# Conv-branch activation tiles shared with the normalised mixer outputs for channel groups 4 and 5

A Trainium2 kernel in Tile, reviewed for correctness before it was run.

## The reference

~~~python
import math
import jax, jax.numpy as jnp
from jax import lax
import numpy as np
D_MODEL = 1024
BATCH = 1
SEQ = 512
DEPTH = 2
N_META = 16
Q_BLOCK = 128
GROUP_HEAD_DIM = 64
D_MIX = D_MODEL
ATTN_HEADS = 8
ATTN_HEAD_DIM = 64
D_ATTN = ATTN_HEADS * ATTN_HEAD_DIM
D_CONV = D_MIX // 4
D_SC = D_MIX - D_ATTN - D_CONV
CONV_KERNEL = 31
SC_KERNEL = 3
D_FF = 2816
FFN_KERNEL = 3
RMS_EPS = 1e-6
LN_EPS = 1e-5
IN_SPLITS = (D_ATTN, D_ATTN, D_ATTN, ATTN_HEADS,
             D_CONV, D_CONV,
             D_SC, D_SC, D_SC)
D_IN = sum(IN_SPLITS)
NEG_INF = -1e30
kernel_name = "hymba_style_fox_conformer_shortconv_hybrid"
def rms_norm(x, g):
    xf = x.astype(jnp.float32)
    y = xf * lax.rsqrt(jnp.mean(xf * xf, axis=-1, keepdims=True) + RMS_EPS)
    return (y * g.astype(jnp.float32)).astype(x.dtype)
def head_rms_norm(y, g):
    b, l, d = y.shape
    yf = y.astype(jnp.float32).reshape(b, l, d // GROUP_HEAD_DIM, GROUP_HEAD_DIM)
    yf = yf * lax.rsqrt(jnp.mean(yf * yf, axis=-1, keepdims=True) + RMS_EPS)
    return (yf.reshape(b, l, d) * g.astype(jnp.float32)).astype(y.dtype)
def layer_norm(x, g, b):
    xf = x.astype(jnp.float32)
    mu = jnp.mean(xf, axis=-1, keepdims=True)
    var = jnp.mean(jnp.square(xf - mu), axis=-1, keepdims=True)
    y = (xf - mu) * lax.rsqrt(var + LN_EPS)
    return (y * g.astype(jnp.float32) + b.astype(jnp.float32)).astype(x.dtype)
def causal_depthwise_conv(x, w):
    k, c = w.shape
    return lax.conv_general_dilated(
        x, w[:, None, :].astype(x.dtype), window_strides=(1,),
        padding=[(k - 1, 0)], dimension_numbers=("NWC", "WIO", "NWC"),
        feature_group_count=c)
def forgetting_attention(q, k, v, log_f):
    L = q.shape[1]
    scale = ATTN_HEAD_DIM ** -0.5
    F = jnp.cumsum(log_f, axis=1).transpose(0, 2, 1)
    def attend(start, end):
        qb = q[:, start:end]
        s = jnp.einsum("bqhd,bkhd->bhqk", qb, k[:, :end],
                       preferred_element_type=jnp.float32) * scale
        s = s + F[:, :, start:end, None] - F[:, :, None, :end]
        mask = jnp.arange(start, end)[:, None] >= jnp.arange(end)[None, :]
        s = jnp.where(mask, s, NEG_INF)
        p = jax.nn.softmax(s, axis=-1)
        return jnp.einsum("bhqk,bkhd->bqhd", p.astype(v.dtype), v[:, :end])
    outs = [attend(0, N_META)]
    for i in range((L - N_META) // Q_BLOCK):
        start = N_META + i * Q_BLOCK
        outs.append(attend(start, start + Q_BLOCK))
    return jnp.concatenate(outs, axis=1)
def mixer_sublayer(h, pre_g, post_g, w_in, b_forget, a_dw_w, a_dw_b, a_ln_g,
                   a_ln_b, a_pw_w, sc_conv_w, head_g, w_out):
    bsz, L, _ = h.shape
    u = rms_norm(h, pre_g)
    z = jnp.einsum("bld,de->ble", u, w_in)
    idx = np.cumsum(IN_SPLITS)[:-1].tolist()
    q, k, v, f_logit, a_val, a_gate, sc_b, sc_c, sc_x = jnp.split(z, idx, axis=-1)
    log_f = jax.nn.log_sigmoid((f_logit + b_forget).astype(jnp.float32))
    hs = (bsz, L, ATTN_HEADS, ATTN_HEAD_DIM)
    y_attn = forgetting_attention(q.reshape(hs), k.reshape(hs), v.reshape(hs), log_f)
    y_attn = y_attn.reshape(bsz, L, D_ATTN)
    a = a_val * jax.nn.sigmoid(a_gate)
    a = causal_depthwise_conv(a, a_dw_w) + a_dw_b
    a = jax.nn.silu(layer_norm(a, a_ln_g, a_ln_b))
    y_conv = jnp.einsum("blc,ce->ble", a, a_pw_w)
    y_sc = sc_b * causal_depthwise_conv(sc_c * sc_x, sc_conv_w)
    y = jnp.concatenate([y_attn, y_conv, y_sc], axis=-1)
    y = jnp.einsum("ble,ed->bld", head_rms_norm(y, head_g), w_out)
    return h + rms_norm(y, post_g)
def ffn_sublayer(h, pre_g, post_g, w_up, conv_w, w_down):
    u = rms_norm(h, pre_g)
    z = jnp.einsum("bld,df->blf", u, w_up)
    z = causal_depthwise_conv(z, conv_w)
    g, up = jnp.split(z, 2, axis=-1)
    y = jnp.einsum("blf,fd->bld", jax.nn.silu(g) * up, w_down)
    return h + rms_norm(y, post_g)
def setup_inputs(seed: int = 0) -> dict:
    key = jax.random.key(seed)
    ks = jax.random.split(key, 20)
    f32 = jnp.float32
    def nrm(k, shape, scale):
        return jax.random.normal(k, shape, f32) * scale
    def gain(k, shape):
        return 1.0 + 0.05 * jax.random.normal(k, shape, f32)
    x = jax.random.normal(ks[0], (BATCH, SEQ, D_MODEL), f32)
    meta_tokens = nrm(ks[1], (N_META, D_MODEL), 1.0)
    col_scale = np.ones((D_IN,), np.float32)
    f0 = 3 * D_ATTN
    col_scale[f0:f0 + ATTN_HEADS] = 0.1
    w_in = nrm(ks[2], (DEPTH, D_MODEL, D_IN), D_MODEL ** -0.5) * jnp.asarray(col_scale)
    b_forget = jax.random.uniform(ks[3], (DEPTH, ATTN_HEADS), f32, 3.0, 6.0)
    return {
        "x": x,
        "meta_tokens": meta_tokens,
        "mix_pre_g": gain(ks[4], (DEPTH, D_MODEL)),
        "mix_post_g": gain(ks[5], (DEPTH, D_MODEL)),
        "w_in": w_in,
        "b_forget": b_forget,
        "a_dw_w": nrm(ks[6], (DEPTH, CONV_KERNEL, D_CONV), CONV_KERNEL ** -0.5),
        "a_dw_b": nrm(ks[7], (DEPTH, D_CONV), 0.02),
        "a_ln_g": gain(ks[8], (DEPTH, D_CONV)),
        "a_ln_b": nrm(ks[9], (DEPTH, D_CONV), 0.02),
        "a_pw_w": nrm(ks[10], (DEPTH, D_CONV, D_CONV), D_CONV ** -0.5),
        "sc_conv_w": nrm(ks[11], (DEPTH, SC_KERNEL, D_SC), SC_KERNEL ** -0.5),
        "head_g": gain(ks[12], (DEPTH, D_MIX)),
        "w_out": nrm(ks[13], (DEPTH, D_MIX, D_MODEL), D_MIX ** -0.5),
        "ffn_pre_g": gain(ks[14], (DEPTH, D_MODEL)),
        "ffn_post_g": gain(ks[15], (DEPTH, D_MODEL)),
        "ffn_w_up": nrm(ks[16], (DEPTH, D_MODEL, 2 * D_FF), D_MODEL ** -0.5),
        "ffn_conv_w": nrm(ks[17], (DEPTH, FFN_KERNEL, 2 * D_FF), FFN_KERNEL ** -0.5),
        "ffn_w_down": nrm(ks[18], (DEPTH, D_FF, D_MODEL), D_FF ** -0.5),
    }
def reference(x, meta_tokens, mix_pre_g, mix_post_g, w_in, b_forget, a_dw_w,
              a_dw_b, a_ln_g, a_ln_b, a_pw_w, sc_conv_w, head_g, w_out,
              ffn_pre_g, ffn_post_g, ffn_w_up, ffn_conv_w, ffn_w_down):
    bsz = x.shape[0]
    meta = jnp.broadcast_to(meta_tokens[None].astype(x.dtype), (bsz, N_META, x.shape[-1]))
    h = jnp.concatenate([meta, x], axis=1)
    for l in range(DEPTH):
        h = mixer_sublayer(h, mix_pre_g[l], mix_post_g[l], w_in[l], b_forget[l],
                           a_dw_w[l], a_dw_b[l], a_ln_g[l], a_ln_b[l], a_pw_w[l],
                           sc_conv_w[l], head_g[l], w_out[l])
        h = ffn_sublayer(h, ffn_pre_g[l], ffn_post_g[l], ffn_w_up[l],
                         ffn_conv_w[l], ffn_w_down[l])
    return h[:, N_META:]
_drawn_inputs = setup_inputs
def setup_inputs(seed=0):
    import zlib
    import numpy as np
    out = dict(_drawn_inputs(seed))
    spreads = {}
    factors = {'a_ln_b': 4.381}
    for name, (base, spread) in spreads.items():
        noise = np.random.default_rng([zlib.crc32(name.encode()), seed]).standard_normal(out[name].shape)
        drawn = base * np.exp(spread * noise) if base else spread * noise
        out[name] = __import__('jax').numpy.asarray(drawn.astype(out[name].dtype))
    for name, factor in factors.items():
        out[name] = (out[name] * factor).astype(out[name].dtype)
    return out
~~~

## The kernel before

This version deadlocked:

~~~text
DeadlockException: Deadlock detected!
Tile raw_316_2856 (needed by I-2857, InstDMACopy from kernel.py::460) is waiting for a slot of tag 'raw' of pool 'wp' (bufs=3); all of that tag's slots are held by raw_258_2319, raw_272_2473, raw_308_2793.
Tile yhi4_280_2577 (needed by I-2651, InstTensorCopy from kernel.py::894) is waiting for a slot of tag 'yhi4' of pool 'yg' (bufs=1); all of that tag's slots are held by yhi4_242_2228.
If the tiles on a line above must be live at the same time, raise bufs= for their tag or give some of them another tag.
  line 1690, in kernel: with tile.TileContext(nc, schedule_with_timeline_sim=True) as tc:
~~~

Parts that the change does not touch are left out, as marked.

~~~python
from collections import deque
from contextlib import ExitStack
import concourse.bass as bass
import concourse.tile as tile
from concourse import mybir
from concourse._compat import with_exitstack
from concourse.masks import make_identity, make_upper_triangular
F32 = mybir.dt.float32
F32R = mybir.dt.float32r
BF16 = mybir.dt.bfloat16
AF = mybir.ActivationFunctionType
ALU = mybir.AluOpType
P = 128
D = 1024
KD = D // P
L = 528
N_META = 16
H = L // 2
DEPTH = 2
HEADS = 8
DH = 64
CK = 31
DFF = 2816
NF = DFF // P
PARTS = (8, 7, 7)
AHEAD = 2
CHUNK = 1056
WCHUNK = 1024
WIDE = 5
SPLIT = {"w_out": 4, "ffn_w_down": 6}
FIRST = {"w_out": 4, "ffn_w_down": 6}
RMS_EPS = 1e-6
LN_EPS = 1e-5
NEG = -1e30
APART = 2
NRS, NCS, APS = 1, 4, 0
GA = True
WP = 0
YE = YF = 9; YM = 4
WE = 0.5
NPT = 3
LATE = 6
WARM, WARM_US = 20, 5.6
GP_DMA = 0.75
_COLS = {}
# ... lines 46 to 51 left out
NPV = _n
NGAIN = _COLS["a_ln_b"]
C_Q, C_K, C_V, C_F, C_AV, C_AG, C_SB, C_SC, C_SX = 0, 512, 1024, 1536, 1544, 1800, 2056, 2312, 2568
# ... lines 55 to 98 left out
SC_COL = {"sc_c": C_SC, "sc_x": C_SX, "sc_b": C_SB}
# ... lines 100 to 148 left out
class Flow:
    HOP = 0.06
# ... lines 151 to 245 left out
def tile_hybrid_trunk(ctx: ExitStack, tc: tile.TileContext, xT, wflat, pv_d, out):
    nc = tc.nc
    PSUM = bass.MemoryType.PSUM
    uid = [0]
    def T(pool, shape, dt, tag, bufs=None):
        uid[0] += 1
        kw = {} if bufs is None else {"bufs": bufs}
        return pool.tile(list(shape), dt, tag=tag, name=f"{tag}_{uid[0]}", **kw)
    const = ctx.enter_context(tc.tile_pool(name="const", bufs=1))
    keep = ctx.enter_context(tc.tile_pool(name="keep", bufs=1))
    wp = ctx.enter_context(tc.tile_pool(name="wp", bufs=3))
    PE, ACT = mybir.EngineType.PE, mybir.EngineType.Activation
    DVE, POOL = mybir.EngineType.DVE, mybir.EngineType.Pool
    psum = T(ctx.enter_context(tc.tile_pool(name="psum", bufs=1, space=PSUM)), [P, 8, 512], F32, "psum")
    pring = [None]
    PAIRS = (0, 5)
# ... lines 262 to 303 left out
    EXPSET = "natural_log_exp_and_others"
# ... lines 305 to 317 left out
    dram = ctx.enter_context(tc.tile_pool(name="dram", bufs=1, space=bass.MemoryType.DRAM))
# ... lines 319 to 702 left out
    QB = [(0, N_META)] + [(N_META + P * i, P) for i in range(4)]
# ... lines 704 to 732 left out
    def mixer(l, ypool, first, close_first, spans, front, rz0_at):
# ... lines 734 to 739 left out
        if not begun_front:
            front = Front(ms.enter_context(tc.tile_pool(name=f"mq{l}", bufs=1, reuse_waits="tile")), first)
        mq = front.pool
        mp = ms.enter_context(tc.tile_pool(name=f"mp{l}", bufs=1, reuse_waits="tile"))
# ... lines 744 to 760 left out
                    last[j] = dve(stt_us(L), lambda j=j, i=i: tap(j, i), last[j], prio=4 if i < CK - LATE else 0.5)
            taps.extend(last)
        def renorm(k):
            c = half_sl(0)
            hi, lo = uhi[:, k:k + 2, c], ulo[:, k:k + 2, c]
            box, slot = {}, Slot()
            def whole():
                box["t"] = two(T(mp, [P, L], F32, "yta", 2))
                nc.vector.tensor_add(box["t"], hi.bitcast(F32), lo.bitcast(F32))
            reads = [first.tok[0, i] for i in range(FIRST["ffn_w_down"])]
            d = dve(dve_us(2 * H), whole, *reads, prio=1, takes=[(un, slot)])
            d = dve(dve_us(2 * H), lambda: nc.vector.tensor_mul(
                box["t"], box["t"], rz0.unsqueeze(1).to_broadcast([P, 2, H])), d, rz0_at[0], prio=1)
            a = act(act_us(2 * H), lambda: nc.scalar.copy(hi, box["t"]), d, prio=1)
            d = dve(dve_us(2 * H), lambda: nc.vector.tensor_sub(lo, box["t"], hi.bitcast(F32)), a, prio=1)
            slot.close(d)
            renormed.append(d)
        un, renormed = Ring(2), []
        def firsts():
            for j in range(2):
                if j:
                    yield [gated_at[0, j]]
                yield from first.steps(1, (True if j else None, 2 * j, 2 * j + 1))
                gated(1, j, first.tok[1, 2 * j + 1])
            conv_taps()
            yield [gated_at[1, 0]]
            yield from first.steps(1, (True, 4, 5))
        if not begun_front:
            for j in range(2):
                gated(0, j, first.tok[0, 2 * j + 1], rz0, rz0_at[0])
            for k in range(0, KD, 2):
                renorm(k)
        flow.thread(firsts())
        flow.run(lambda: not flow.threads)
        sc, sc_at = {}, {}
        def sc_c(j):
            t = sc[j] = T(mq, [P, L], F32, "sccx")
            def use(hf, ps, tok, rz=None):
                c = half_sl(hf)
                if rz is not None:
                    e = dve(dve_us(H), lambda: nc.vector.tensor_mul(t[:, c], ps, rz), tok, prio=0)
                    sc_at[j, "c", hf] = dve(dve_us(H), lambda: nc.vector.tensor_mul(t[:, c], t[:, c], rz), e, prio=0)
                    return [e]
                sc_at[j, "c", hf] = act(act_us(H), lambda: nc.scalar.copy(t[:, c], ps), tok)
                return [sc_at[j, "c", hf]]
            return use
        def sc_x(j):
            t = sc[j]
            cx = T(mq, [P, L + 2], F32, "cxp")
            nc.gpsimd.memset(cx[:, :2], 0.0)
            got = []
            def shift(i):
                if i == 2:
                    nc.vector.tensor_scalar(t, in0=cx[:, 2:], scalar1=col("sc_w", 3 * j + 2), scalar2=None, op0=ALU.mult)
                else:
                    nc.vector.scalar_tensor_tensor(t, in0=cx[:, i:i + L], scalar=col("sc_w", 3 * j + i), in1=t,
                                                   op0=ALU.mult, op1=ALU.add)
            def use(hf, ps, tok, rz=None):
                c = half_sl(hf)
                got.append(dve(dve_us(H), lambda: nc.vector.tensor_mul(cx[:, 2 + H * hf:2 + H * (hf + 1)], ps, t[:, c]),
                               tok, sc_at[j, "c", hf], prio=0))
                if hf:
                    d = got
                    for i in (2, 0, 1):
                        d = [dve(stt_us(L), lambda i=i: shift(i), *d, prio=3)]
                    sc_at[j, "x"] = d[0]
                return [got[-1]]
            return use
        def sc_b(j):
            t = sc[j]
            def use(hf, ps, tok):
                c = half_sl(hf)
                d = dve(dve_us(H), lambda: nc.vector.tensor_mul(t[:, c], ps, t[:, c]), tok, sc_at[j, "x"], prio=0)
                sc_at[j, "b", hf] = d
                if hf:
                    flow.thread(sc_norm(j), True)
                return [d]
            return use
        evacs = []
        for i, make in ((4, sc_c), (5, sc_x)):
            use = make(0)
            for hf in range(2):
                evacs += use(hf, first.ps[hf, i], first.tok[hf, 5], rz0 if hf == 0 else None)
        flow.run(lambda: all(t.time is not None for t in evacs + renormed + list(gated_at.values())))
        close_first()
        ap = ms.enter_context(tc.tile_pool(name=f"ap{l}", bufs=1, side="right", reuse_waits="tile"))
        banks = {"mm": Ring((0, 1)), "s1": Ring((3, 4)), "st": Ring((5, 6)), "acc": Ring((2, 7))}
        rings = {"p": Ring(NPT), "rs": Ring(2)}
        def bank(kind):
            slot = yield from flow.grab(banks[kind])
            return psum[:, slot.buf], slot
        def proj(use):
            blk = yield from flow_w()
            w = blk.w
            for hf in range(2):
                d, slot = yield from bank("mm")
                d = d[:, :H]
                for k in range(KD):
                    mm3({hf: d}, w, [k], u_rhs, start=k == 0, stop=k == KD - 1)
                    tok = flow.mm(3 * mm_us(H))
                    if k < KD - 1:
                        yield
                if hf:
                    blk.slot.close(tok)
                slot.close(*use(hf, d, tok))
                yield
        def ytiles(i):
            return (T(ypool, [P, L], F32R, f"yhi{i}"), T(ypool, [P, L], F32R, f"ylo{i}"))
        def rsq(x, slot, eps, tok, prio=1):
            mine = Slot()
            box = {}
            us = act_us(H)
            def ln():
                box["r"], box["t"] = (T(mp, [P, H], F32, f"rs_{i}", 2) for i in "rt")
                nc.scalar.activation(box["r"], x, AF.Ln, bias=c_eps[eps] if eps else 0.0)
            a = act(us, ln, tok, prio=prio, takes=[(rings["rs"], mine)])
            b = act(us, lambda: nc.scalar.activation(box["r"], box["r"], AF.Exp, scale=-0.5), a, prio=prio)
            c = act(us, lambda: nc.scalar.activation(box["t"], box["r"], AF.Square), b, prio=prio)
            d = dve(dve_us(H), lambda: nc.vector.scalar_tensor_tensor(
                box["t"], in0=x, scalar=eps, in1=box["t"], op0=ALU.add, op1=ALU.mult), c, prio=prio)
            slot.close(a, d)
            e = dve(dve_us(H), lambda: nc.vector.scalar_tensor_tensor(
                box["t"], in0=box["t"], scalar=3.0, in1=box["r"], op0=ALU.subtract, op1=ALU.mult), d, prio=prio)
            return box, mine, e
        def head_norm(i, yt, hf, x, slot, eps, tok):
            if hf == 0:
                y[i] = ytiles(i)
            yhi, ylo = y[i]
            c = half_sl(hf)
            box, mine, e = rsq(x, slot, eps, tok)
            f = dve(stt_us(H), lambda: nc.vector.scalar_tensor_tensor(
                yt[:, c], in0=yt[:, c], scalar=gcol("head_g", i), in1=box["t"], op0=ALU.mult, op1=ALU.mult), e)
            mine.close(f)
            g = act(act_us(H), lambda: nc.scalar.copy(yhi[:, c], yt[:, c]), f)
            d = dve(dve_us(H), lambda: nc.vector.tensor_sub(ylo[:, c], yt[:, c], yhi[:, c].bitcast(F32)), g)
            y_at[i, hf] = [g, d]
            return d
        def plain_head_norm(i, yt, sq, toks, waits=()):
            sqs = [act(act_us(H), lambda hf=hf: nc.scalar.activation(sq[:, half_sl(hf)], yt[:, half_sl(hf)], AF.Square),
                       toks[hf], *waits) for hf in range(2)]
            out = []
            for hf in range(2):
                yield [sqs[hf]]
                ps, slot = yield from bank("mm")
                nc.tensor.matmul(ps[:, :H], lhsT=bd, rhs=sq[:, half_sl(hf)], start=True, stop=True)
                out.append(head_norm(i, yt, hf, ps[:, :H], slot, RMS_EPS, flow.mm(4 * mm_us(H))))
                yield
            return out
        def sc_norm(j):
            sq = T(mq, [P, L + 2], F32, "cxp")[:, :L]
            yield from plain_head_norm(6 + j, sc[j], sq, [sc_at[j, "b", hf] for hf in range(2)])
            sc_done[j] = True
        sc_done = {}
        fx = T(ap, [P, 5, HEADS], F32, "fx")
        nc.gpsimd.memset(fx, 0.0)
        vals = T(ap, [P, 5, HEADS, DH], F32, "vals")
        nc.gpsimd.memset(vals[:, 4], 0.0)
        pw_place[0] = lambda: T(ap, [P, 1024], F32R, "pw")
        gt = T(ap, [P, 5, HEADS], F32, "gt")
        causal = T(ap, [P, 400], BF16, "causal")
        nc.gpsimd.memset(causal, 0.0)
        nc.gpsimd.affine_select(out=causal[:, 400 - P:], in_=causal[:, 400 - P:], compare_op=ALU.is_ge, fill=NEG, base=0,
                                pattern=[[-1, P]], channel_multiplier=1)
        kh = [[T(ap, [P, L], F32R, f"k{i}{p}") for p in range(2)] for i in range(4)]
        qh = [[T(ap, [P, L], F32R, f"q{i}{p}") for p in range(2)] for i in range(4)]
        def rows(hd):
            main = DH * (hd % 2)
            aux = DH - main
            return slice(main, main + DH), slice(aux, aux + DH), slice(aux + 32, aux + 33)
        for i in range(4):
            _, other, mrow = rows(i)
            aux = other.start
            mset(kh[i][0][other], 0.0)
            mset(kh[i][0][mrow], 1.0)
            mset(qh[i][0][aux:aux + 32], 1.0)
            mset(qh[i][0][aux + 32:aux + 64], 0.0)
        g_hl = [T(mp, [P, L], F32, "sq", 2)[:HEADS].bitcast(F32R) for _ in range(2)]
        pts = [T(ap, [P, P0[5]], F32, f"p{i}") for i in range(NPT)]
        for t in pts:
            nc.gpsimd.memset(t[:, P0[4]:], 0.0)
        v_at = {}
        def v_proj(j):
            blks = []
            for _ in range(2):
                blks.append((yield from flow_w()))
            wv = [b.w for b in blks]
            nw = wv[0][0].shape[-1]
            fs, vs = [], []
            def out(b, n, ps, tok):
                src = ps[:n, :256].rearrange("p (h d) -> p h d", d=DH)
                c = _COLS["b_forget"]
                a = act(act_us(256), lambda: nc.scalar.copy(vals[:n, b, 4 * j:4 * j + 4], src), tok)
                vs.append(a)
                if nw == 256:
                    return [a]
                fs.append(dve(0.2, lambda: nc.vector.tensor_add(fx[:n, b, :], ps[:n, 256:nw], pv[:n, c:c + HEADS]),
                              tok, prio=0))
                return [a, fs[-1]]
            for b in range(5):
                n = min(P, L - P * b)
                ps, slot = yield from bank("mm")
                for k in range(KD):
                    w = wv[k // 4]
                    for p, (wi, ui) in enumerate(((0, 0), (0, 1), (1, 0))):
                        nc.tensor.matmul(ps[:n, :nw],
                                         lhsT=(uhi, ulo)[ui][:, k, P * b:P * b + n],
                                         rhs=w[wi][:, k % 4, :],
                                         start=k == 0 and p == 0, stop=k == KD - 1 and p == 2)
                    tok = flow.mm(3 * mm_us(nw))
                    if k < KD - 1:
                        yield
                if b == 4:
                    for blk in blks:
                        blk.slot.close(tok)
                slot.close(*out(b, n, ps, tok))
                yield
            v_at[j] = vs
            if nw > 256:
                flow.thread(forget_gate(fs), True)
        def forget_gate(toks):
            fe = T(ap, [P, 5, HEADS], F32, "fe")
            pre = T(ap, [P, 5, HEADS], F32, "fpre")
            a = act(0.21, lambda: nc.scalar.activation(fe, fx, AF.Abs), *toks, prio=0)
            b = act(0.21, lambda: nc.scalar.activation(fe, fe, AF.Exp, scale=-1.0), a, prio=0)
            b = act(0.21, lambda: nc.scalar.activation(fe, fe, AF.Ln, bias=c_one), b, prio=0)
            c = dve(0.2, lambda: nc.vector.tensor_scalar(fx, in0=fx, scalar1=-1.0, scalar2=0.0, op0=ALU.mult, op1=ALU.max),
                    a, prio=0)
            d = dve(0.2, lambda: nc.vector.tensor_add(fe, fe, fx), b, c, prio=0)
            e = dve(0.1, lambda: nc.vector.memset(pre[:, 0, :], 0.0), prio=0)
            for i in range(4):
                e = dve(0.2, lambda i=i: nc.vector.tensor_add(pre[:, i + 1, :], pre[:, i, :], fe[:, i, :]), d, e, prio=0)
            yield [e]
            ps, slot = yield from bank("s1")
            flat = "p a b -> p (a b)"
            nc.tensor.matmul(ps[:, :5 * HEADS], lhsT=tri, rhs=fe.rearrange(flat), start=True, stop=False)
            nc.tensor.matmul(ps[:, :5 * HEADS], lhsT=ones_f, rhs=pre.rearrange(flat), start=False, stop=True)
            g = dve(0.25, lambda ps=ps: nc.vector.tensor_copy(gt.rearrange(flat), ps[:, :5 * HEADS]), flow.mm(0.9), prio=0)
            slot.close(g)
            yield [g]
            los = []
            for b0, b1 in ((0, 3), (3, 5)):
                ps, slot = yield from bank("s1")
                for b in range(b0, b1):
                    n = min(P, L - P * b)
                    nc.tensor.transpose(ps[:HEADS, P * (b - b0):P * (b - b0) + n], gt[:n, b, :], ident[:n, :n])
                z = min(P * b1, L)
                c = slice(P * b0, z)
                w = z - P * b0
                a = act(act_us(w), lambda ps=ps, c=c, w=w: nc.scalar.copy(g_hl[0][:, c], ps[:HEADS, :w]),
                        flow.mm(0.3 * (b1 - b0)), prio=0)
                los.append(dve(dve_us(w), lambda ps=ps, c=c, w=w: nc.vector.tensor_sub(
# ... lines 1012 to 1165 left out
        psums = [T(ap, [P, L - P], F32, f"psum{i}") for i in range(2)]
        p_sum, s_free = {}, {}
        att, acc_at, norm_at, norm_mm = {}, {}, {}, {}
        def weighing():
            flat = slice(N_META, L)
            for pr in range(HEADS // 2):
                pair = (2 * pr, 2 * pr + 1)
                yield [When(lambda: v_at.get(pr // 2))] + [When(lambda hd=hd: p_at.get((hd, "all"))) for hd in pair]
                x, x_slot = yield from bank("acc")
                y, y_slot = yield from bank("acc")
                z, z_slot = yield from bank("s1")
                def both(d, lhsT, rhs, start, stop):
                    for e, hd in enumerate(pair):
                        nc.tensor.matmul(d[DH * e:DH * (e + 1)], lhsT=lhsT(hd), rhs=rhs(hd), start=start, stop=stop)
                us = 0.18
                for b in range(5):
                    s0 = max(N_META, P * b)
                    val = lambda hd, b=b: vals[:, b, hd, :]
                    if b == 0:
                        both(z[:, :N_META], val, lambda hd: p_box[hd][:, :N_META], True, True)
                        us += 0.22
                    both(x[:, s0 - N_META:L - N_META], val,
                         lambda hd, b=b, s0=s0: p_box[hd][:, P0[b] + s0 - P * b:P0[b + 1]], b == 0, b == 4)
                    us += max(0.22, 4 * mm_us(L - s0))
                one = lambda hd: root
                both(z[:, N_META:2 * N_META], one, lambda hd: p_box[hd][:, :N_META], True, True)
                both(y[:, :P - N_META], one, lambda hd: p_box[hd][:, N_META:P], True, True)
                both(y[:, P - N_META:L - N_META], one, lambda hd: psums[hd % 2], True, False)
                both(y[:, L - 2 * N_META:L - N_META], one, lambda hd: p_box[hd][:, P0[4]:], False, True)
                us += 0.44 + 4 * mm_us(P - N_META) + 4 * mm_us(L - P)
                tok = flow.mm(us)
                for hd in pair:
                    p_slot[hd].close(tok)
                    s_free[hd] = [tok]
                yt, sq = T(mp, [P, L], F32, "yta", 2), T(mp, [P, L], F32, "sq", 2)
                s2 = T(mp, [P, L], F32, "s2", 1)
                zq = T(mp, [P, 2 * N_META], F32, "zq", 2)
                waits = norm_at.get(pr - 2, [zero])
                w = L - N_META
                a = act(act_us(w), lambda: nc.scalar.activation(s2[:, flat], y[:, :w], AF.Square), tok, *s2_at, prio=0)
                c = act(act_us(w), lambda: nc.scalar.activation(sq[:, flat], x[:, :w], AF.Square), tok, *waits, prio=0)
                g = act(act_us(2 * N_META), lambda: nc.scalar.activation(zq, z[:, :2 * N_META], AF.Square), tok, prio=0)
                h0 = act(act_us(N_META), lambda: nc.scalar.copy(yt[:, :N_META], z[:, :N_META]), tok, *waits)
                h1 = act(act_us(w), lambda: nc.scalar.copy(yt[:, flat], x[:, :w]), tok, *waits)
                d0 = dve(0.19, lambda: nc.vector.tensor_add(sq[:, :N_META], zq[:, :N_META], zq[:, N_META:]), g, *waits, prio=0)
                d1 = dve(dve_us(w), lambda: nc.vector.tensor_add(sq[:, flat], sq[:, flat], s2[:, flat]), a, c, prio=0)
                y_slot.close(a)
                x_slot.close(c, h1)
                z_slot.close(g, h0)
                s2_at[:] = [d1]
                att[pr] = yt, sq
                acc_at[pr] = [h0, h1, d0, d1]
                yield
        s2_at = []
        def exponentials():
            for hd in range(HEADS):
                yield [When(lambda: max_at.get(hd)), When(lambda: q2_at.get(hd))]
                for b in range(5):
                    spans = [(0, N_META), (N_META, L)] if b == 0 else [(P * b, L)]
                    for s0, s1 in spans:
                        tok = yield from logits(hd, b, s0, s1)
                        begun[hd] = [tok]
                        if b == 4:
                            st_at[hd] = [tok]
                        yield
        def att_norms():
            for pr in range(HEADS // 2):
                yield [When(lambda: acc_at.get(pr))]
                yt, sq = att[pr]
                toks, out = [], []
                for hf in range(2):
                    ps, slot = yield from bank("s1")
                    nc.tensor.matmul(ps[:, :H], lhsT=bd, rhs=sq[:, half_sl(hf)], start=True, stop=True)
                    toks.append(flow.mm(4 * mm_us(H)))
                    out.append(head_norm(pr, yt, hf, ps[:, :H], slot, 0.0, toks[-1]))
                    yield
                norm_at[pr] = out + toks
        def conv_tail(blk):
            w = blk.w
            yield taps
            a2 = [ytiles(4), ytiles(5)]
            sq = [T(mq, [P, L + CK - 1], F32, "apad", 2) for _ in range(2)]
            us, vs = act_us(H), dve_us(H)
            at = {}
            for hf in range(2):
                c = half_sl(hf)
                ps, slot = yield from bank("mm")
                for j in range(2):
                    nc.tensor.matmul(ps[:, :H], lhsT=om_c, rhs=conv[j][:, c], start=j == 0, stop=j == 1)
                tok = flow.mm(8 * mm_us(H))
                subs = []
                for j in range(2):
                    subs.append(dve(vs, lambda j=j, ps=ps, c=c: nc.vector.tensor_sub(
                        conv[j][:, c], conv[j][:, c], ps[:, :H]), tok))
                    at[hf, j] = act(us, lambda j=j, c=c: nc.scalar.activation(sq[j][:, c], conv[j][:, c], AF.Square), subs[-1])
                slot.close(*subs)
                yield
            done = {}
            def silu(j, c, box, mine, e):
                n, s = conv[j][:, c], sq[j][:, c]
                f = dve(stt_us(H), lambda: nc.vector.scalar_tensor_tensor(
                    n, in0=n, scalar=gcol("a_ln_g", j), in1=box["t"], op0=ALU.mult, op1=ALU.mult), e)
                mine.use(f)
                f = dve(vs, lambda: nc.vector.tensor_scalar(n, in0=n, scalar1=col("a_ln_b", j), scalar2=None, op0=ALU.add), f)
                g = act(us, lambda: nc.scalar.activation(s, n, AF.Exp, scale=-1.0), f)
                g = act(us, lambda: nc.scalar.activation(s, s, AF.Ln, bias=c_one), g)
                g = act(us, lambda: nc.scalar.activation(s, s, AF.Exp, scale=-1.0), g)
                f = dve(vs, lambda: nc.vector.tensor_mul(n, n, s), g)
                g = act(us, lambda: nc.scalar.copy(a2[j][0][:, c], n), f)
                return dve(vs, lambda: nc.vector.tensor_sub(a2[j][1][:, c], n, a2[j][0][:, c].bitcast(F32)), g)
            for hf in range(2):
                c = half_sl(hf)
                yield [at[hf, 0], at[hf, 1]]
                ps, slot = yield from bank("mm")
                for j in range(2):
                    nc.tensor.matmul(ps[:, :H], lhsT=om_c, rhs=sq[j][:, c], start=j == 0, stop=j == 1)
                box, mine, e = rsq(ps[:, :H], slot, LN_EPS, flow.mm(8 * mm_us(H)))
                done[hf] = [silu(j, c, box, mine, e) for j in range(2)]
                mine.close()
                yield
            got = {}
            for hf in range(2):
                yield done[hf]
                if not hf:
                    yts = conv
                    sqs = [t[:, :L] for t in sq]
                    for m in range(2):
                        flow.thread(plain_head_norm(4 + m, yts[m], sqs[m], [
                            When(lambda m=m, h=h: [got[m, h]] if (m, h) in got else None) for h in range(2)]), True)
                for m in range(2):
                    ps, slot = yield from bank("mm")
                    mm3({hf: ps[:, :H]}, w, range(2), lambda b, k, hf: a2[k][b][:, half_sl(hf)],
                        cols=slice(P * m, P * (m + 1)))
                    tok = flow.mm(6 * mm_us(H))
                    got[m, hf] = act(us, lambda ps=ps, m=m, hf=hf: nc.scalar.copy(yts[m][:, half_sl(hf)], ps[:, :H]), tok)
                    slot.close(got[m, hf])
                    yield
            blk.slot.close(tok)
        def fill():
            for kind, j in mixer_steps()[2:]:
                if kind == "v":
                    yield from v_proj(j)
                elif kind == "q":
                    yield from q_proj(j)
                elif kind == "k":
                    yield from k_proj(j)
                elif kind == "pw":
                    blk = yield from flow_w()
                    flow.thread(conv_tail(blk), True)
                else:
                    if j == 1 and kind == "sc_c":
                        yield [When(lambda: [zero] if 0 in sc_done else None)]
                    yield from proj({"sc_c": sc_c, "sc_x": sc_x, "sc_b": sc_b}[kind](j))
        over = set()
        def then(name, gen):
            yield from gen
            over.add(name)
            if over >= {"maxima", "fill"} and 0 not in early.t and name in ("maxima", "fill"):
                pair = list(banks["mm"].slots)
                banks["mm"].slots = banks["s1"].slots
                early.begin(0, PAIRS[0], *pair)
            if over == {"maxima", "fill", "exponentials"}:
                early.begin(1, PAIRS[1], *banks["st"].slots)
        for g in (then("maxima", maxima()), weighing(), att_norms(), then("exponentials", exponentials()),
                  then("fill", fill())):
            flow.thread(g)
        flow.run(lambda: len(over) == 3 and flow.settled())
        return y, y_at, early
    def finish(norms, h, h_at, spans, ks, rhs, y_at, yp, gpost, gpre, nsplit, first=None, rz=None, scaled=None,
               early=None):
        merge = rz is None
        ws = blocks_w(KD) if early is None else early.ws + blocks_w(KD - 2)
        if first is not None:
            first.ws = blocks_w(FIRST["ffn_w_down" if merge else "w_out"])
        n = [z - a for a, z in spans]
        out_at = {}
        def evac(m, hf, src, tok, slot):
            a, z = spans[hf]
            d = yp[:, m:m + 2, a:z]
            if merge:
                e = dve(dve_us(2 * n[hf]), lambda: nc.vector.tensor_add(d, d, src), tok, prio=0)
                slot.close(e)
                a = norms.square(("y", hf), m, d, n[hf], e, prio=0)
                y_out[hf, m] = [act(act_us(n[hf]) + 0.06, lambda i=i: nc.scalar.activation(
                    d[:, i, :], d[:, i, :], AF.Copy, scale=gpost[:, m + i:m + i + 1]), a, prio=0.6 * hf) for i in range(2)] if GA else []
                return
            es = [act(act_us(n[hf]) + 0.06, lambda i=i: nc.scalar.activation(
                d[:, i, :], src[:, i, :], AF.Copy, scale=gpost[:, m + i:m + i + 1]), tok, prio=0) for i in range(2)]
            slot.close(norms.square(("y", hf), m, src, n[hf], tok, prio=0), *es)
            y_out[hf, m] = es
        y_out = {}
        rz0_at = []
        alone = merge and first is None
        if alone:
            norms.alone["y", 1] = 1
        def evac_alone(m, i, src, tok):
            hf = 1
            a, z = spans[hf]
            d = yp[:, m + i, a:z]
            e = dve(dve_us(n[hf]), lambda: nc.vector.tensor_add(d, d, src), tok, prio=0)
            b = norms.square_alone(("y", hf), 1 + i, d, n[hf], e, prio=0)
            y_out.setdefault((hf, m), []).append(act(act_us(n[hf]) + 0.06, lambda: nc.scalar.activation(
                d, d, AF.Copy, scale=gpost[:, m + i:m + i + 1]), b, prio=0.6))
            return e
        def products():
            m1 = KD - nsplit
            for m0, z in [(m, m + 2) for m in range(0, m1, 2)] + [(m1, KD)]:
                for hf in range(2):
                    if m0 == 0 and early is not None:
                        yield [When(lambda: early.tok.get(hf))]
                        evac(0, hf, early.t[hf][:, :, :n[hf]], early.tok[hf][0], early.slot[hf])
                        continue
                    if m0 == 0:
                        if hf:
                            continue
                        slots = []
                        for _ in range(2):
                            slots.append((yield from flow.grab(pring[0]["mm"])))
                        t = [mmt(x.buf) for x in slots]
                        for group in (ks[:-1], ks[-1:]):
                            for h in range(2):
                                for i in range(2):
                                    yield [ws[i].tok]
                                    for k in group:
                                        yield y_at(k)
                                        mm3({h: t[h][:, i, :n[h]]}, ws[i].w, [k], rhs, start=k == ks[0], stop=k == ks[-1])
                                        tok = flow.mm(3 * mm_us(n[h]))
                                        yield
                                if k == ks[-1]:
                                    evac(0, h, t[h][:, :, :n[h]], tok, slots[h])
                        for b in ws[:2]:
                            b.slot.close(tok)
                        continue
                    for m in range(m0, z, 2):
                        slot = yield from flow.grab(pring[0]["mm"])
                        t = mmt(slot.buf)
                        es = []
                        for i in range(2):
                            b = ws[m + i]
                            yield [b.tok]
                            for k in ks:
                                yield y_at(k)
                                mm3({hf: t[:, i, :n[hf]]}, b.w, [k], rhs, start=k == ks[0], stop=k == ks[-1])
                                tok = flow.mm(3 * mm_us(n[hf]))
                                yield
                            if hf:
                                b.slot.close(tok)
                                if alone and m == KD - 2:
                                    es.append(evac_alone(m, i, t[:, i, :n[hf]], tok))
                        if es:
                            slot.close(*es)
# ... lines 1417 to 1453 left out
    def wide_pool(name, pairs=()):
# ... lines 1455 to 1457 left out
        wx[0] = st.enter_context(tc.tile_pool(name=name, bufs=WIDE, side="right", reuse_waits="tile"))
# ... lines 1459 to 1465 left out
    ypool = ctx.enter_context(tc.tile_pool(name="yg", bufs=1))
# ... lines 1467 to 1469 left out
    front = Front(ms.enter_context(tc.tile_pool(name="mq0", bufs=1, reuse_waits="tile")), first)
    with tc.tile_pool(name="pre", bufs=2, reuse_waits="tile") as sp, tc.manual_schedule(engines=every):
# ... lines 1472 to 1529 left out
    for l in range(DEPTH):
# ... lines 1531 to 1546 left out
        with tc.tile_pool(name=f"fp{l}", bufs=2, reuse_waits="tile") as fp:
# ... lines 1548 to 1656 left out
def kernel(**inputs):
# ... lines 1658 to 1686 left out
    args = [nc.dram_tensor(k, v.shape, mybir.dt.from_np(v.dtype), kind="ExternalInput").ap()
            for k, v in arrays.items()]
    args.append(nc.dram_tensor("out_0_dram", (P, KD, L - N_META), F32, kind="ExternalOutput").ap())
# ... lines 1690 to 1695 left out
~~~

## The change

The pointwise conv's input `a2` and the normalised outputs `y[4]` and `y[5]` were two generations of the same single-buffer tags `yhi4`/`ylo4` and `yhi5`/`ylo5`. The second generation could not get its slot. This version registers the `a2` tiles as `y[4]` and `y[5]`, and `head_norm` allocates only when no tile is registered. The normalised result then overwrites `a2` in place, half by half, with no extra SBUF.

~~~diff
--- before.py
+++ after.py
@@ -882,9 +882,9 @@
             e = dve(dve_us(H), lambda: nc.vector.scalar_tensor_tensor(
                 box["t"], in0=box["t"], scalar=3.0, in1=box["r"], op0=ALU.subtract, op1=ALU.mult), d, prio=prio)
             return box, mine, e
         def head_norm(i, yt, hf, x, slot, eps, tok):
-            if hf == 0:
+            if i not in y:
                 y[i] = ytiles(i)
             yhi, ylo = y[i]
             c = half_sl(hf)
             box, mine, e = rsq(x, slot, eps, tok)
@@ -1287,8 +1287,9 @@
             for hf in range(2):
                 yield done[hf]
                 if not hf:
                     yts = conv
+                    y.update({4 + m: a2[m] for m in range(2)})
                     sqs = [t[:, :L] for t in sq]
                     for m in range(2):
                         flow.thread(plain_head_norm(4 + m, yts[m], sqs[m], [
                             When(lambda m=m, h=h: [got[m, h]] if (m, h) in got else None) for h in range(2)]), True)
~~~

## The check

The check is the build for the chip, then a run in the instruction-level simulator with its race detector on. The run must end, and the outputs must be finite and agree with the reference within bounds. The ways it can end:

A. it passes
B. a data race: two accesses to the same memory (SBUF, PSUM or DRAM) that nothing orders, a PSUM bank conflict among them
C. a semaphore race: a wait that different increments can meet, or an increment or clear that is not ordered with a wait and can change what the wait sees
D. deadlock or hang: instructions wait on each other for ever, whether the build finds the cycle, the simulator stops, or the run times out
E. NaN or inf turns up in an output or on the way
F. wrong values: finite, but they differ from the reference by more than the check allows
G. a read of memory that was never written or still holds another tile's data, or an access out of bounds
H. the build refuses the kernel: no space, an operand or instruction that the hardware rules do not allow, or a check of the builder such as low-precision accumulation
I. the chip stops the program with an error

## The review, before the run

**The reported deadlock.** `yhi4_242` is the tile from `a2 = [ytiles(4), ytiles(5)]`. `yhi4_280` came from `y[i] = ytiles(i)` in `head_norm`, and its first writer is the ScalarE copy `nc.scalar.copy(yhi[:, c], yt[:, c])`. That copy belongs to half 0. The old tile is still written for half 1 by `silu` (`nc.scalar.copy(a2[j][0][:, c], n)`) and read by the half-1 pointwise matmuls. ScalarE runs in order, so a copy waiting for the slot blocks the half-1 work that must release it.

With one generation per layer, the slot wait disappears. The `ylo4`, `yhi5` and `ylo5` waits, which would have followed, go with it. The `raw_316` wait fits a consequence: with ScalarE stopped, the users of the older `raw` tiles stop too.

**Least trusted place: in-place overwrite of `a2[0]`.** Both output groups m=0 and m=1 read `a2[0]` and `a2[1]` through `a2[k][b][:, half_sl(hf)]`. The norm for group 4 starts once `got[0, hf]` exists, which is before the m=1 matmuls of that half are necessarily emitted. No token makes `head_norm(4, ...)` wait for m=1. If its write were emitted first, Tile would order the m=1 read after it, giving wrong values without a race.

- From `got[0, hf]` the norm chain is Square, the `bd` matmul, Ln, Exp, Square, three VectorE ops, then the copy into `yhi`.
- The Trainium skill's page "ScalarE: Activation LUTs" gives about 186 ns + 0.833·N for an ACTIVATE with immediate operands, so about 0.41 µs at N=264. The chain is over 3 µs before any queueing.
- The m=1 group needs one `mm` bank and its own matmuls. Its predecessor's bank closes at `got[0, hf]`, when the norm thread has not yet finished its Square.
- Even if the norm takes a bank first, `slot.close(a, d)` frees that bank two VectorE ops before the write.

The margin is timing within the flow model, not a stated dependency, but it looks ample. Group 5 is safe outright: `got[1, hf]` follows every pointwise read of that half.

**Half 0 against half 1.** The norm of half 0 may run before `silu` and the matmuls of half 1. `half_sl(0)` and `half_sl(1)` are disjoint, so nothing is lost. Within a half, Tile sees the earlier matmul reads and orders the overwrite after them.

**Emission order.** No token, bank request or duration changed. The flow should emit the same instruction order as before, and that trace completed before the scheduler found the cycle.

**Dictionary `y`.** `conv_tail` does not assign `y`, so `y.update` reaches the mixer's dictionary. The `y` in `weighing` is a local PSUM view. `mixer` returns `y`, which suggests a fresh dictionary per layer; its initialisation is not shown. Groups 0–3, 6 and 7 still allocate at half 0. The update precedes both norm threads. Consumers use `y_at[i, hf]`, still set in `head_norm`, so registering `y[4]` early publishes nothing prematurely.

**Other reuse in the tail.** `yts = conv`: `got` writes a half only after `yield done[hf]`, when both `silu` calls of that half are emitted. `sqs` reuses `sq`: the Square of a half follows `got` and therefore the last `s` read. Both are unchanged.

**Types and initialisation.** `a2` already came from `ytiles`, so shape `[P, L]` and F32R match. Both halves are written before being read. PSUM use and accumulation flags are untouched.

**Remaining doubt.** The previous build stopped inside a layer, so later slot cycles, layer 1 and the numerics were not shown to work. Several helpers are omitted.

A 70%, B 3%, C 1%, D 11%, E 1%, F 9%, G 2%, H 3%, I 0%.

Forecast: A

## The result

The version gave wrong values.

~~~text
output 0 (1, 512, 1024): relative error 2.802e-01 (under 2e-2 is asked for); farthest at (0, 147, 788): -2.705667495727539 for 1.5035605430603027
~~~

## The repair

A later version passed the same check. Against the failing version:

~~~diff
--- before.py
+++ after.py
@@ -1286,19 +1286,19 @@
             got = {}
             for hf in range(2):
                 yield done[hf]
                 if not hf:
                     yts = conv
                     y.update({4 + m: a2[m] for m in range(2)})
                     sqs = [t[:, :L] for t in sq]
                     for m in range(2):
                         flow.thread(plain_head_norm(4 + m, yts[m], sqs[m], [
-                            When(lambda m=m, h=h: [got[m, h]] if (m, h) in got else None) for h in range(2)]), True)
+                            When(lambda m=m, h=h: [got[0, h], got[1, h]] if (1, h) in got else None) for h in range(2)]), True)
                 for m in range(2):
                     ps, slot = yield from bank("mm")
                     mm3({hf: ps[:, :H]}, w, range(2), lambda b, k, hf: a2[k][b][:, half_sl(hf)],
                         cols=slice(P * m, P * (m + 1)))
                     tok = flow.mm(6 * mm_us(H))
                     got[m, hf] = act(us, lambda ps=ps, m=m, hf=hf: nc.scalar.copy(yts[m][:, half_sl(hf)], ps[:, :H]), tok)
                     slot.close(got[m, hf])
                     yield
             blk.slot.close(tok)
~~~

## Why

**The fault.** The change makes one pair of tiles serve two purposes. `y.update({4 + m: a2[m] for m in range(2)})` hands `a2[0]` and `a2[1]` to `head_norm`, which now writes its result over them: `nc.scalar.copy(yhi[:, c], yt[:, c])`, then the `tensor_sub` into `ylo`.

Both output groups of the pointwise conv read both tiles. `mm3` runs over `range(2)` with `a2[k][b][:, half_sl(hf)]`, so the m=1 product of a half needs `a2[0]` as well as `a2[1]`.

The norm thread of group 4 was gated only on its own group: `[got[m, h]] if (m, h) in got else None`. For m=0 that opens at `got[0, h]`, which `conv_tail` sets before the m=1 matmuls of that half. After it, `conv_tail` yields and must take another bank through `yield from bank("mm")`. No token holds the norm of group 4 back meanwhile.

**How it becomes wrong values.** Instructions enter the program as the flow emits them, and dependencies follow that order. When the copy into `a2[0]` is emitted ahead of the m=1 matmuls, the framework makes those matmuls wait for the copy. They then multiply the normalised group-4 output instead of the conv activation. The two accesses are ordered, so there is no race; the data is written and finite. Group 5 is wrong in that half, and `w_out` spreads it over all 1024 features.

**What the message localises.** Position 147 of the output is position 163 with the 16 meta tokens. That is below `H` = 264. The attention and all convs are causal, so an error there starts at or before position 163. Half 0 was therefore hit in at least one layer.

**The repair.** The one changed line gates both norm threads on `[got[0, h], got[1, h]] if (1, h) in got else None`. `got[1, h]` is set after the m=1 `mm3` call, so all pointwise reads of the half come before any overwrite. The framework then makes the overwrite wait for those reads. This cures the order rather than hiding an error, and the repaired version passed.

For group 5 the old gate `got[1, h]` already followed every pointwise read of the half, so the added `got[0, h]` is not what the repair needed. `if i not in y` and `y.update(...)` stay in the passing version, so reusing the tiles in place is sound once gated. The failing run reached its outputs, so the old slot deadlock was gone.

**Not settled.** The evidence does not show which layer was hit, or whether half 1 was too. The emitted order is not printed; it is inferred from the wrong values and the one-line repair. Nor does the evidence show what delayed the m=1 group: `flow.grab`, the meaning of the second argument of `flow.thread`, and the body of `mm3` are left out. That `mm3` emits its matmuls at once is inferred from the direct `nc.tensor.matmul` calls elsewhere.

## On a chip

Yes: the wrong order is fixed in the emitted program, so the chip would also feed the overwritten `a2[0]` to the m=1 matmuls and return finite wrong numbers without an error. This rests on the code and on the simulator's result; no chip run is shown.

## The review in hindsight

The review found the exact place, named the missing token and the symptom ("giving wrong values without a race"), and still forecast A with F at 9%. The step that went wrong is "The margin is timing within the flow model, not a stated dependency, but it looks ample."

It assumed that the m=1 group gets its bank promptly. It compared over 3 µs of norm chain with "one `mm` bank and its own matmuls", and of the competitors for that bank it weighed only the m=0 product and the norm itself. `"mm": Ring((0, 1))` has two banks, and `proj`, `v_proj`, `sc_norm`, the norm threads of groups 4 and 5 and `conv_tail` all ask for them. Once `maxima` and `fill` are over, `then` can even swap that ring for the `s1` slots. Noting that `slot.close(a, d)` frees the norm's bank early does not show that `conv_tail` receives it.

No timing was needed. The gate reads `got[m, h]` with m=0, while `mm3(..., range(2), ...)` for m=1 reads `a2[0]`, so the dependency is missing on paper. The previous deadlock could have prompted the same question: the group-4 copy waited on a tile whose users had not all finished. The half-1 work that the review named is enough to explain that wait, but the review did not ask whether the half-0 m=1 matmuls were also among those users.

Its finding that the group-5 overwrite comes late enough agrees with the code and with the repair.

## What to carry to other kernels

When two tiles are merged into one to save a slot, list every reader of the old contents and check that each is emitted before the first overwrite of the part it reads. A gate that was enough for separate tiles may cover only one of those readers. Automatic dependency tracking keeps the emitted order, right or wrong, so an overwrite emitted too early can give finite wrong values and no race report. Where only estimated time separates a reader from the overwrite, count the dependency as missing; here the reader also had to win a shared bank.
